# A change to a kernel

A Trainium2 kernel in raw Bass. Each change is traced through the code before it is run; then its result is given, and at the end why.

## The inputs

From the reference program:

~~~python
D_MODEL = 1024
BATCH = 1
SEQ = 512
DEPTH = 2
GRID_W = 64
CTX_LEN = 256
N_MIXERS = 2
N_FNET_LAYERS = (DEPTH + 1) // 2
N_RWKV_LAYERS = DEPTH // 2
N_VRES_LAYERS = N_RWKV_LAYERS - 1
FNET_GROUPS = 4
FNET_GROUP_DIM = D_MODEL // FNET_GROUPS
HEAD_SIZE = 64
N_HEADS = D_MODEL // HEAD_SIZE
D_DECAY_LORA = 64
D_AAA_LORA = 64
D_MV_LORA = 32
D_GATE_LORA = 128
N_DIRS = 2
N_EXPERTS = 16
D_EXPERT = 1024
CAPACITY_FACTOR = 2
NORM_EPS = 1e-6
LNX_EPS = 64e-5
HEAD_DIM = 64
N_GROUP_HEADS = 4
GROUP_WIDTH = N_GROUP_HEADS * HEAD_DIM
MIX_WIDTH = 4 * GROUP_WIDTH
MLA_Q_RANK = 256
MLA_KV_RANK = 128
MLA_NOPE = 64
MLA_ROPE = 32
MLA_V = 64
SWA_KV_HEADS = 2
SWA_WINDOW = 128
IDX_HEADS = 8
IDX_DIM = 32
DSA_TOPK = 256
FOX_HEADS = 4
D_FF = 4 * D_MODEL
ROPE_THETA = 10000.0
Q_BLOCK = 128
EPS = 1e-6
IN_WIDTH = sum(IN_SPLITS)
_drawn_inputs = setup_inputs
def setup_inputs(seed=0):
    out = dict(first_inputs(seed))
    for name, value in second_inputs(seed + 1).items():
        if name != "x":
            out[name + "_2"] = value
    return out
def setup_inputs(seed=0):
    import zlib
    import numpy as np
    out = dict(_drawn_inputs(seed))
    spreads = {}
    factors = {'ada_b': 3.033,
     'fnet_bo': 7.535,
     'rw_w1': 3.38,
     'rw_w2': 3.361,
     'rw_lnx_b': 8.0,
     'mla_q_norm_2': 8.0,
     'mla_kv_norm_2': 5.794,
     'swa_sinks_2': 8.0,
     'fox_b_f_2': 3.88}
    for name, (base, spread) in spreads.items():
        noise = np.random.default_rng([zlib.crc32(name.encode()), seed]).standard_normal(out[name].shape)
        drawn = base * np.exp(spread * noise) if base else spread * noise
        out[name] = __import__('jax').numpy.asarray(drawn.astype(out[name].dtype))
    for name, factor in factors.items():
        out[name] = (out[name] * factor).astype(out[name].dtype)
    return out
~~~

## The kernel

This version passes the check below. Parts that the changes do not touch are left out, as marked.

~~~python
import concourse.bass as bass
from concourse import mybir
from contextlib import ExitStack, contextmanager
import math
import numpy as np
D = 1024
KT = D // 128
NX, NC = 512, 256
NE = 16
CAPX, CAPC = 2 * NX // NE, 2 * NC // NE
FILL = CAPX + CAPC
HALF = 512
# ... lines 13 to 19 left out
HEADS = 4
# ... lines 21 to 167 left out
AT_BANK, AT_FREE = {}, {}
# ... lines 169 to 182 left out
class Steps:
    def __init__(self, order):
        self.order, self.last = order, 0
    def next(self, *name):
        at = place_in(self.order, name)
        n, self.last = at - self.last, at
# ... lines 189 to 194 left out
    def rest(self):
        n, self.last = len(self.order) - self.last, 0
# ... lines 197 to 201 left out
    def at(self, more=0):
        v = self.n + more
        for i, per in self.loops:
            v = i * per + v
        return v
# ... lines 207 to 239 left out
class Side:
    def __init__(self, eng, K):
        self.eng, self.K = eng, K
        self.t = {k: Tally() for k in ("slab", "filled", "fed", "asked", "answered", "nd", "na", "np", "more")}
        self.bank, self.width = 0, 8
        self.doubled = False
    def add(self, name):
        self.t[name].n += 1
        return 1
# ... lines 249 to 254 left out
    def reuses(self):
        return self.bank >= self.width
    def reused(self):
        return self.t["filled"].at(1 - self.width)
    def next_bank(self):
        self.bank += 1
        return self.K.banks[(self.bank - 1) % self.width]
# ... lines 262 to 273 left out
        at = self.slot()
# ... lines 275 to 278 left out
        first = {k: t.n for k, t in self.t.items()}
# ... lines 280 to 290 left out
def build(nc, slabs_d, vecs_d, tabs1_d, tabs2_d, aux_d, lora_d, x_d, ctx_d, out_d, kv_d):
# ... lines 292 to 296 left out
    with stack:
        def sb(name, shape):
            return stack.enter_context(nc.sbuf_tensor(name, shape, f32))
        def sem(name):
            return stack.enter_context(nc.semaphore(name))
        ring = [sb(f"ring{s}", [128, KT, HALF]) for s in range(RING)]
        resx, resc = sb("resx", [128, KT, NX]), sb("resc", [128, KT, NC])
        hx, hc = sb("hx", [128, KT, NX]), sb("hc", [128, KT, NC])
# ... lines 305 to 310 left out
        P = [stack.enter_context(nc.psum_tensor(f"bank{i}", [128, 512], f32)) for i in range(8)]
        slab_loaded = [sem(f"slab_loaded{s}") for s in range(2 * RING)]
        at_pe, at_dve, at_act, pe_steps = (sem(n) for n in ("at_pe", "at_dve", "at_act", "pe_steps"))
        rk_pe, rk_dve, rk_act, rk_pool = (sem(n) for n in ("rk_pe", "rk_dve", "rk_act", "rk_pool"))
# ... lines 315 to 320 stand in the diff
        tok_filled, tok_drained, rows_stored = (sem(n) for n in ("tok_filled", "tok_drained", "rows_stored"))
        index_summed, index_ready, gathered, pool_steps = (sem(n) for n in ("index_summed", "index_ready", "gathered", "pool_steps"))
        slab_used, filled, drained, fed, mix_used = (sem(n) for n in ("slab_used", "filled", "drained", "fed", "mix_used"))
        asked, answered, tables_loaded, aux_loaded, stored = (sem(n) for n in ("asked", "answered", "tables_loaded", "aux_loaded", "stored"))
# ... lines 325 to 341 left out
        ident, ones, headones = tab("ident"), tab("ones"), tab("headones")
# ... lines 343 to 350 left out
        segx = (resx, hx, NX, 0)
        segc = (resc, hc, NC, 1)
        sqx, sqc = cut(work, 0, KT, NX), cut(work, KT * NX, KT, NC)
        rstd = cut(work, KT * (NX + NC), NX + NC)
        sqx0, sqc0 = cut(work, 8192, KT, NX), cut(work, 8192 + KT * NX, KT, NC)
        sqx3 = cut(work, 8192, KT, NX)
# ... lines 357 to 375 left out
        FN_TILES = [(hx, 0, 128, AE, 0), (hx, 128, 128, AE, 1), (hx, 257, 128, AO, 0), (hx, 385, 127, AO, 1),
# ... lines 377 to 410 left out
        Rx, o = cut(work, 0, KT + 2, NX), (KT + 1) * NX
# ... lines 412 to 499 left out
        of, rows_b = o2, {}
# ... lines 501 to 503 left out
        sum_down = [cut(work, of + 1024 * i, 8, 128) for i in range(4)]
# ... lines 505 to 519 left out
        def down_weights(w):
            w = w[:, :, :].rearrange("p a b -> p (a b)").rearrange("p (a b) -> p a b", a=16)
            return {f"a{i + 1}{k + 1}": w[:, k:16:2, 128 * i:128 * i + 128] for i in range(2) for k in range(2)}
        sq2 = cut(work, o2, KT, NX)
# ... lines 524 to 541 left out
        lows, sums, esink = ([cut(hcf, o + at + HEADS * j, HEADS) for j in range(2)] for at in (0, 8, 16))
        rstd2 = PT[:, 0, :]
        OT = hx
# ... lines 545 to 567 left out
        def ex_count(order, l, i, name, first=0):
# ... lines 569 to 595 left out
        def _(sp):
# ... lines 597 to 605 left out
            def single(first, last, apart):
                for n in range(first, last):
                    sp.wait_ge(slab_used, n + 1 - apart)
                    load(n + RING)
            def experts(l, first, apart):
                ahead = RING if l == 0 else 2 * RING
                others = {1: ("act", "g0"), 3: ("dve", "hid0"), 5: ("act", "g1"), 7: ("dve", "hid1"), 10: ("dve", "ys0"), 11: ("dve", "ys1")}
                def pair(i, last=False):
                    by_pe = 0
                    for q in range(12):
# ... lines 616 to 627 left out
                        elif not last or q < 9:
# ... lines 629 to 679 left out
        def _(pe):
            me = Side(pe, K)
            t = me.t
            def mm(out, lhsT, rhs, k, n):
                return pe.matmul(out, lhsT, rhs, start=(k == 0), stop=(k == n - 1))
            def square_sum(k, parts):
                pe.wait_ge(norm_act, me.next("na"))
                for sq, b, n in parts:
# ... lines 688 to 693 stand in the diff
                pe.wait_ge(norm_act, me.t["na"].at(k + 1 - KT))
            def transposed(parts):
                if me.reuses():
                    pe.wait_ge(drained, me.reused())
                b = me.next_bank()
# ... lines 699 to 727 stand in the diff
            def ada_slab(n):
                pe.wait_ge(slab_loaded[me.slot()], me.landed())
                w = me.next_slab()
# ... lines 731 to 752 left out
            for k in range(KT):
                square_sum(k, [(sqx0, P[6], NX), (sqc0, P[7], NC)])
            me.t["na"].n += 1 + KT
            me.t["nd"].n += KT
            with me.loop("ada", ADA_SLABS // RING - 1):
                for n in range(RING):
                    pe.wait_ge(drained, me.t["filled"].at(1 - RING))
                    ada_slab(n)
            pe.wait_ge(fed, me.next("fed"))
            pe.wait_ge(drained, me.first_bank())
# ... lines 763 to 767 left out
            pe.wait_ge(drained, me.first_bank())
# ... lines 769 to 774 left out
            for pair in range(2):
                for i, (src, at, n, part, _) in enumerate(FN_TILES):
                    if me.reuses():
                        pe.wait_ge(drained, me.reused())
# ... lines 779 to 790 left out
            pe.wait_ge(drained, me.first_bank())
# ... lines 792 to 798 left out
            for g in range(4):
                for part in range(2):
                    if me.reuses():
                        pe.wait_ge(drained, me.reused())
# ... lines 803 to 809 left out
            pe.wait_ge(drained, me.reused())
            even(me.next_bank(), lambda a: a.rearrange("p (g f) -> p g f", g=4)[:, :, 128])
            pe.wait_ge(fed, me.next("fed"))
            pe.wait_ge(drained, me.first_bank())
            me.width = 6
            me.t["slab"].n += 2
            for f in range(KT):
                if f % 4 == 0:
                    pe.wait_ge(norm_pool, 3 + f // 4)
                for part in range(2):
                    if me.reuses():
                        pe.wait_ge(drained, me.reused())
# ... lines 822 to 824 left out
                        m = mm(b[:, 0:n], wsum[part][:, 4 * (f // 4) + g, 128 * (f % 4):128 * (f % 4) + 128], (FE, FO)[part][:, g, :], g, 5 - part)
                        if f == 4 and part == 1 and g == 0:
                            m.then_inc(slab_used, 3)
# ... lines 828 to 836 stand in the diff
                W = NX + NC * ctx
                me.t["nd"].n += 2 * KT
                me.t["na"].n += 1 + KT
                pe.wait_ge(drained, me.first_bank())
# ... lines 841 to 843 left out
                def htile(k, tt):
                    return hx[:, k, tt * 128:(tt + 1) * 128] if tt < 4 else hc[:, k, (tt - 4) * 128:(tt - 3) * 128]
                for k in range(KT):
                    shifted(k)
                    m = mm(P[0][0:NE, :], router[:, l, k, :], hx[:, k, :], k, KT)
# ... lines 849 to 861 left out
                for tt in range(tiles):
# ... lines 863 to 874 left out
                for j in range(4, 2 * tiles):
# ... lines 876 to 885 left out
                pe.wait_ge(tok_drained, 12 * l + 2 * tiles)
                pe.wait_ge(drained, me.first_bank())
# ... lines 888 to 901 left out
                with me.loop("expert_ctx" if ctx else "expert", NE // 2) as i:
# ... lines 903 to 935 left out
                    def turned(h):
# ... lines 937 to 1065 left out
            def banks(p, *name, after=()):
# ... lines 1067 to 1069 left out
                for engine in ("dve", "act", "pool"):
                    order = {"dve": RK_DVE, "act": RK_ACT, "pool": RK_POOL}[engine]
                    last = max(((-step[1], place_in(order, step[2:])) for step in list(after) + freed if step[0] == engine), default=None)
                    if last:
                        pe.wait_ge(*rk_done(engine, p + last[0], *order[last[1] - 1]))
# ... lines 1075 to 1160 left out
            def other_term(outs, d, b, q, part):
                c = GC * b + q
                if part == 0:
                    return heads2(outs[0][:, q * CH:(q + 1) * CH], BK[d][:, c, CH:128], Vt[:, c, :], first=q == 0, last=False, across=True)
                return heads2(outs[1][:, q * CH:(q + 1) * CH], Vt[:, c, :], QK[d][:, c - GC, :], first=q == 0, last=False, across=True)
# ... lines 1166 to 1180 left out
            def chunk_sums(p, d, b, beside=None):
# ... lines 1182 to 1185 left out
                for q, c in enumerate(chunks(b)):
                    m = heads2(outs[0][:, q * CH:(q + 1) * CH], BK[d][:, c, 0:CH], WU[:, c, CH:128], first=False, last=q == GC - 1)
# ... lines 1188 to 1190 left out
                if b:
                    for q, c in enumerate(chunks(b)):
                        m = heads2(outs[1][:, q * CH:(q + 1) * CH], WU[:, c, CH:128], QB[d][:, c - GC, :], first=False, last=q == GC - 1)
# ... lines 1194 to 1206 left out
            for p in range(KT):
                for d in range(2):
# ... lines 1209 to 1217 left out
                    for l in range(1, 6):
# ... lines 1219 to 1223 left out
                        if (d, l) == (1, 1):
                            head_sums(p, "var", sqs, "act", ("sq",))
# ... lines 1226 to 1249 left out
                chain(KT, 1, j)
            head_sums(KT, "mean", Y, "dve", ("yf", 1))
            head_sums(KT, "var", sqs, "act", ("sq",))
# ... lines 1253 to 1259 stand in the diff
                    square_sum(k, [(sq2, b, NX)])
                me.t["na"].n += 1
                me.t["nd"].n += KT
            me.t["na"].n -= 1
            def at_ready(l, *name, after=()):
                for engine, order in (("dve", AT_DVE), ("act", AT_ACT)):
                    last = max((place_in(order, step[1:]) for step in list(after) + AT_FREE.get(name, []) if step[0] == engine), default=0)
                    if last:
                        pe.wait_ge(*at_done(engine, l, *order[last - 1]))
# ... lines 1269 to 1273 left out
            with me.loop("layer", 2) as l:
                ak = Steps(AT_PE)
                def product(name, w, c0):
                    out = at_ready(l, "x", name)
                    for k in range(KT):
                        m = mm(out[:, :], w[:, k, c0:c0 + 128], hx[:, k, :], k, KT)
                    m.then_inc(at_pe, ak.one("x", name))
                def by_token(out, w, c0, n, tt):
                    for k in range(KT):
                        m = mm(out, hx[:, k, tt * 128:(tt + 1) * 128], w[:, k, c0:c0 + n], k, KT)
# ... lines 1284 to 1326 left out
                def turned(u, h):
# ... lines 1328 to 1342 left out
                def turned_rows(u):
                    out = at_ready(l, "OT", u, after=[("dve", "ev", u)])
                    for j in range(2):
                        m = pe.transpose(out[:, j * 128:(j + 1) * 128], rowsO[:, j * 128:(j + 1) * 128], ident)
                    m.then_inc(at_pe, ak.one("OT", u))
                me.t["na"].n += 1
                me.t["nd"].n += KT
                pe.wait_ge(drained, me.first_bank())
# ... lines 1351 to 1374 left out
                for j, tiles in enumerate(((0, 1), (2,))):
                    out = at_ready(l, "ss", j, after=[("act", "x", "ackv")])
                    for k, f in enumerate(tiles):
                        m = mm(out[:, :], ones, S[:, f, :], k, len(tiles))
# ... lines 1379 to 1434 left out
                for u in range(len(ATTENTION)):
                    more = u + 1 < len(ATTENTION)
                    turned(u, 0)
                    turned(u, 1)
# ... lines 1439 to 1443 left out
                    turned(u, 2)
                    times_values(u, 1)
                    turned(u, 3)
# ... lines 1447 to 1449 left out
                    times_values(u, 3).then_inc(at_pe, ak.one("A", u))
                turned_rows(len(ATTENTION) - 1)
# ... lines 1452 to 1462 stand in the diff
                            if each:
                                each(k)
                            m = mm(ff_result(n, name), left[:, k, :], right[:, k, :], k, count)
                            if name == "p3" and k == 0 and last:
                                m.then_inc(slab_used, 1)
                        return m
                    def summed(step):
                        pe.wait_ge(ff_pool, l * (4 * FF) + (4 * n + step))
                        if turned:
                            pe.wait_ge(ff_turned, l * 4 + step)
                    if n >= 2:
                        pe.wait_ge(ff_drained, l * FF + (n - 1))
                    term("p1", a["a11"], b["b11"], ready and ready(0))
                    term("p2", a["a12"], b["b21"], ready and ready(1))
                    summed(1)
                    if made is not None:
                        pe.wait_ge(ff_made, made)
# ... lines 1480 to 1487 stand in the diff
                        pe.wait_ge(ff_turned, l * 4 + 4)
                    if n >= 1:
                        pe.wait_ge(ff_act, l * (2 * FF) + 2 * n)
                    term("p4", a["a22"], b["t4"])
                    pe.wait_ge(ff_pool, l * (4 * FF) + (4 * n + 4))
                    term("p3", sums[3], b["b22"]).then_inc(ff_pe, 1)
                def input_ready(half):
                    return lambda k: scaled(4 * half + k)
                for c in range(2):
                    for sl in range(4):
                        pe.wait_ge(slab_loaded[me.slot()], me.landed())
                        w = me.next_slab()
                        for q in range(2):
                            first = (c, sl, q) == (0, 0, 0)
                            block_of(12 * c + 2 * sl + q, up_weights(w, q), [z[q] for z in sum_up], h_b,
                                     ready=input_ready if first else None, turned=first, last=q == 1)
                    for j in range(4):
                        pe.wait_ge(slab_loaded[me.slot()], me.landed())
# ... lines 1506 to 1518 stand in the diff
            me = Side(act, K)
            t = me.t
            def tile_square(k, segs, wait=True):
                if wait:
                    act.wait_ge(norm_dve, me.next("nd"))
                for res, sq in segs:
                    m = act.activation(sq[:, k, :], res[:, k, :], ACT.Square)
                m.then_inc(norm_act, me.add("na"))
            def tile_squares(segs, wait=True):
                for k in range(KT):
                    tile_square(k, segs, wait)
            def root(root, parts):
                act.wait_ge(norm_pe, me.next("np"))
                at = 0
                for b, n in parts:
                    act.activation(root[:, at:at + n], b[:, 0:n], ACT.Ln, bias=tiny, scale=1.0 / D)
                    at += n
                act.drain()
                act.activation(root[:, 0:at], root[:, 0:at], ACT.Exp, scale=-0.5).then_inc(norm_act, me.add("na"))
            def shifts(segs, l, which):
                for k in range(KT):
                    act.wait_ge(norm_dve, me.next("nd"))
                    for h, j in segs:
                        m = act.activation(h[:, k, :], h[:, k, :], ACT.Identity, bias=mod[:, l, 3 * which, k, j:j + 1])
                    m.then_inc(norm_act, me.add("na"))
            both = [(resx, sqx), (resc, sqc)]
# ... lines 1545 to 1549 left out
            root(rstd, [(P[6], NX), (P[7], NC)])
            act.wait_ge(norm_pool, 2)
            act.wait_ge(asked, me.next("asked"))
            for k in range(KT):
                act.activation(hx[:, k, 0:256], hx[:, k, 0:256], ACT.Identity, bias=mod[:, 0, 0, k, 0:1], scale=ghalf[:, k, 0:1])
                act.activation(hx[:, k, 257:512], hx[:, k, 257:512], ACT.Copy, scale=ghalf[:, k, 0:1]).then_inc(norm_act, me.add("na"))
            me.t["nd"].n += KT
# ... lines 1557 to 1561 left out
            root(rstd, [(P[6], NX), (P[7], NC)])
            shifts([(hx, 0), (hc, 1)], 0, 1)
# ... lines 1564 to 1566 left out
            def moe(l, ctx):
                tiles = 6 if ctx else 4
                act.wait_ge(asked, me.next("asked"))
                act.activation(aff[:, 0:tiles, :], aff[:, 0:tiles, :], ACT.Exp)
                act.drain().then_inc(answered, me.add("answered"))
                for j in range(2 * tiles):
# ... lines 1573 to 1579 left out
                if ctx:
                    act.wait_ge(tok_drained, 2 * tiles)
                    for tt in range(tiles):
# ... lines 1583 to 1586 left out
                with me.loop("expert_ctx" if ctx else "expert", NE // 2) as i:
# ... lines 1588 to 1593 left out
                    def turned(h):
# ... lines 1595 to 1604 left out
                    turned(0)
                    turned(1)
# ... lines 1607 to 1615 left out
            root(rstd, [(P[6], NX), (P[7], NC)])
            act.wait_ge(late_ready, 1)
            shifts([(hx, 0), (hc, 1)], 1, 0)
# ... lines 1619 to 1628 left out
            for what, half in WIDE:
                for b, m4, at, n in wide(what, half):
                    f = 4 * half + m4
                    dst = Rx[:, 1 + f, :] if what == "r" else {"k": Kst, "v": Vst}[what][:, f, at:at + n]
# ... lines 1633 to 1673 left out
            def squares(p):
                act.wait_ge(*rk_done("dve", p, "cen"))
                act.activation(sqs, Yc, ACT.Square).then_inc(rk_act, rk.next("sq"))
# ... lines 1677 to 1740 left out
                assert rk.rest() == 0
            squares(KT)
            variance_logs(KT)
# ... lines 1744 to 1750 stand in the diff
            act.wait_ge(asked, me.next("asked"))
            act.dma_start(tabs2, tabs2_d).then_inc(tables_loaded, 16)
            tile_squares([(resx, sq2)])
            root(rstd2, [(P[0], NX)])
            tile_squares([(resx, sq2)])
            with me.loop("layer", 2) as l:
                root(rstd2, [(P[7], NX)])
                me.t["nd"].n += KT
# ... lines 1759 to 1779 left out
                def exponentials(u, pair):
                    v, i = ATTENTION[u]
                    n = span(v, i)[1] - span(v, i)[0]
                    for h in pair:
# ... lines 1784 to 1787 left out
                        act.activation(S[:, h, 0:n], at_bank("L", u, h)[:, 0:n], ACT.Exp, bias=low, scale=-1.0, accum_out=sums[u % 2][:, h:h + 1])
# ... lines 1789 to 1795 left out
                def rows_back(u):
                    v, i = ATTENTION[u]
                    j = 2 * VARIANTS_OUT.index(v)
                    act.wait_ge(*at_done("pe", l, "OT", u))
                    act.activation(OT[:, j:j + 2, 128 * i:128 * i + 128], at_bank("OT", u)[:, 0:256].rearrange("p (a n) -> p a n", a=2),
# ... lines 1801 to 1816 left out
                act.activation(S[:, 0:2, :], S[:, 0:2, :], ACT.Exp, scale=-0.5).then_inc(at_act, ak.one("root"))
# ... lines 1818 to 1847 left out
                    weights_back(u, 3)
                    if more:
                        exponentials(u + 1, (2, 3))
# ... lines 1851 to 1857 stand in the diff
                        for k in (2 * (n - FF + 3), 2 * (n - FF + 3) + 1):
                            tile_square(k, [(resx, hx)])
                    act.wait_ge(ff_pe, l * FF + (n + 1))
# ... lines 1861 to 1864 left out
                for k in (KT - 2, KT - 1):
                    tile_square(k, [(resx, hx)])
            root(rstd2, [(P[7], NX)])
            for k in range(KT):
                act.wait_ge(norm_dve, me.next("nd"))
                act.dma_start(out_d[128 * k:128 * k + 128, :], hx[:, k, :]).then_inc(stored, 16)
            act.wait_ge(stored, 16 * KT)
        @block.vector
        def _(v):
# ... lines 1874 to 1888 left out
            def rooted():
                me.t["na"].n += KT + 1
                v.wait_ge(norm_act, me.t["na"].at())
            def scaled(segs, root, gain):
                for k in range(KT):
                    at = 0
                    for res, h, n, j in segs:
                        m = v.scalar_tensor_tensor(h[:, k, :], res[:, k, :], gain(k, j), root[:, at:at + n], ALU.mult, ALU.mult)
                        at += n
                    m.then_inc(norm_dve, me.add("nd"))
# ... lines 1899 to 1905 left out
            for n in range(RING):
                v.wait_ge(filled, me.next("filled"))
                v.tensor_copy(adarow[:, n * 128:(n + 1) * 128], P[n][:, 0:128])
                v.drain().then_inc(drained, 1)
            with me.loop("ada", ADA_SLABS // RING - 1) as i:
                for n in range(RING):
# ... lines 1912 to 1914 left out
                    v.drain().then_inc(drained, 1)
            v.drain().then_inc(fed, me.add("fed"))
            me.first_bank()
            for n in range(0, ADA_SLABS, 4):
# ... lines 1919 to 1922 left out
                v.drain().then_inc(drained, 1)
# ... lines 1924 to 1932 left out
            me.t["na"].n += 1 + 2 * KT
# ... lines 1934 to 1936 left out
            for k in range(KT):
                v.tensor_scalar(hc[:, k, 0:128], hc[:, k, 0:128], ghalf[:, k, 1:2], mod[:, 0, 0, k, 1:2], ALU.mult, ALU.add)
                v.tensor_scalar(hc[:, k, 129:256], hc[:, k, 129:256], ghalf[:, k, 1:2], None, ALU.mult).then_inc(norm_dve, me.add("nd"))
            me.first_bank()
            for pair in range(2):
                for _, _, n, part, j in FN_TILES:
# ... lines 1943 to 1946 left out
                    v.tensor_copy(dst, b[0:n, 0:w]).then_inc(drained, 1)
            v.drain().then_inc(fed, me.add("fed"))
            me.first_bank()
            for g in range(4):
                for dst, n in ((FE, 386), (FO, 382)):
                    v.wait_ge(filled, me.next("filled"))
                    b = me.next_bank()
                    v.tensor_copy(dst[:, g, :], b[:, 0:n]).then_inc(drained, 1)
            v.wait_ge(filled, me.next("filled"))
            v.tensor_copy(FM[0:4, :], me.next_bank()[0:4, 0:386]).then_inc(drained, 1)
            v.drain().then_inc(fed, me.add("fed"))
            me.first_bank()
            me.width = 6
            v.wait_ge(answered, me.next("answered"))
            for f in range(KT):
                for part in range(2):
                    v.wait_ge(filled, me.next("filled"))
                    b = me.next_bank()
                    for res, n, j, at in ((resx, NX, 0, 0), (resc, NC, 1, (257, 255)[part])):
                        half = n // 2
                        first, last = res[:, f, part:half + 1 - part], res[:, f, n - 1:half:-1]
# ... lines 1968 to 1970 left out
                        m = v.scalar_tensor_tensor(last, far, (mod[:, 0, 2, f, j:j + 1], ngate[:, f, j:j + 1])[part], last, ALU.mult, ALU.add)
                    m.then_inc(drained, 1)
                    d = v.drain()
                d.then_inc(norm_dve, me.add("nd"))
            me.width = 8
            def moe(l, ctx):
                tiles = 6 if ctx else 4
                W = NX + NC * ctx
                segs = [segx, segc] if ctx else [segx]
# ... lines 1980 to 1982 left out
                scaled(segs, rstd, modulated(l, 1))
# ... lines 1984 to 1993 left out
                v.drain().then_inc(drained, 1)
# ... lines 1995 to 2002 left out
                v.drain().then_inc(drained, 1)
# ... lines 2004 to 2013 left out
                v.drain().then_inc(drained, 1)
                if ctx:
                    v.wait_ge(filled, me.next("filled"))
                    v.tensor_copy(left[32:rows, 0:NC], P[0][32:rows, 0:NC])
                    v.drain().then_inc(drained, 1)
# ... lines 2019 to 2033 left out
                for b, first, n in ((P[7], 0, 4), (P[0], 4, 2))[:1 + ctx]:
                    v.wait_ge(filled, me.next("filled"))
                    v.tensor_copy(stok[:, first:first + n, 0:NE], b[:, 0:n * NE].rearrange("p (t e) -> p t e", e=NE)).then_inc(drained, 1)
# ... lines 2037 to 2099 left out
            v.drain().then_inc(norm_dve, KT)
# ... lines 2101 to 2125 left out
            for k in range(KT):
                v.wait_ge(norm_act, me.t["na"].at(k + 1 - KT))
# ... lines 2128 to 2259 left out
            for z in (Y, Rx[:, 0, :], lnx, lnxn, pp, bonus, lw, Yc, sqs, Zs, ETs):
# ... lines 2261 to 2320 left out
            normed(KT)
            with_bonus(KT)
            gated(KT)
# ... lines 2324 to 2333 stand in the diff
            v.drain().then_inc(norm_dve, KT)
            me.t["nd"].n += KT
            rooted()
            scaled([(resx, resx, NX, 0)], rstd2, lambda k, j: vec("final_g")[:, k:k + 1])
            with me.loop("layer", 2) as l:
# ... lines 2339 to 2380 left out
                def rows_out(u):
                    v.wait_ge(*at_done("act", l, "exp", u, HEADS - 1))
                    if ATTENTION[u][0] == "swa":
                        tt(sums[u % 2], sums[u % 2], esink[u % 2], ALU.add)
                        v.drain()
                    v.reciprocal(sums[u % 2], sums[u % 2])
                    v.drain()
                    v.wait_ge(*at_done("pe", l, "A", u))
                    v.tensor_tensor(rowsO.rearrange("p (h n) -> p h n", h=HEADS), at_bank("A", u)[:, 0:256].rearrange("p (h n) -> p h n", h=HEADS),
                                    bc(sums[u % 2].unsqueeze(2), 128, HEADS, 64), ALU.mult).then_inc(at_dve, ak.one("ev", u))
# ... lines 2391 to 2395 left out
                segs = [(resx, hx, NX, 0)]
                rooted()
                scaled(segs, rstd2, lambda k, j: pv[:, k:k + 1])
# ... lines 2399 to 2422 left out
                v.wait_ge(*at_done("act", l, "root"))
# ... lines 2424 to 2465 left out
                    rows_out(u)
                    if u == 3:
                        hidden(3)
# ... lines 2469 to 2478 stand in the diff
                me.first_bank()
                v.drain()
                v.tensor_tensor(h_t["t3"], hx[:, 4:8, 256:512], hx[:, 0:4, 256:512], ALU.subtract).then_inc(ff_turned, 1)
                v.drain()
                v.tensor_tensor(h_t["t1"], hx[:, 0:4, 256:512], hx[:, 0:4, 0:256], ALU.subtract).then_inc(ff_turned, 1)
                v.drain()
                v.tensor_tensor(h_t["t2"], hx[:, 4:8, 256:512], h_t["t1"], ALU.subtract).then_inc(ff_turned, 1)
                v.drain()
                v.tensor_tensor(h_t["t4"], h_t["t2"], hx[:, 4:8, 0:256], ALU.subtract).then_inc(ff_turned, 1)
# ... lines 2488 to 2507 left out
                for c in range(2):
                    for i in range(8):
                        b11, b21, b22, t1, t2, t3, t4 = (rows_b[name][:, i, :] for name in RB)
# ... lines 2511 to 2521 left out
                    for j in range(4):
                        near, far = slice(0, 256), slice(256, 512)
                        combined(12 * c + 8 + j, lambda: plus(resx[:, 2 * j, near], c11, resx[:, 2 * j, near]))
                        for k, half, part in ((2 * j, far, c12), (2 * j + 1, near, c21), (2 * j + 1, far, c22)):
                            m = plus(resx[:, k, half], part, resx[:, k, half])
                            if c and half == far:
                                m.then_inc(norm_dve, me.add("nd"))
                        v.drain()
            rooted()
            scaled([(resx, hx, NX, 0)], rstd2, lambda k, j: vec("final2")[:, k:k + 1])
        @block.gpsimd
        def _(pool):
            me = Side(pool, K)
            pool.wait_ge(norm_act, KT + 1)
            for res, u, n, at in ((resx, ux, NX, 0), (resc, uc, NC, NX)):
                pool.tensor_tensor(u, res[:, :, :], rstd[:, at:at + n].unsqueeze(1).to_broadcast([128, KT, n]), ALU.mult)
            pool.drain()
            for u, h, n, j in ((ux, hx, NX, 0), (uc, hc, NC, 1)):
# ... lines 2540 to 2549 left out
            for half in range(2):
                pool.wait_ge(slab_loaded[me.slot()], me.landed())
# ... lines 2552 to 2557 stand in the diff
                pool.sem_inc(pool_steps)
                pool.indirect_dma_start(rowsx, None, rows_d, bass.IndirectOffsetOnAxis(index[:, 0:1], 0)).then_inc(gathered, 16)
# ... lines 2560 to 2579 left out
            rk.last = len(RK_POOL) - 2
# ... lines 2581 to 2583 left out
            for p in range(KT):
                for d in range(2):
# ... lines 2586 to 2599 left out
                                pool.drain()
                                m = pool.tensor_tensor(XT[:, cs_, :], NL[:, cs_, :], eye2.unsqueeze(1).to_broadcast([128, GC, CH]), ALU.add)
                            m.then_inc(rk_pool, rk.one("nl", d, l, b))
# ... lines 2603 to 2611 stand in the diff
                    pool.drain()
                    pool.tensor_tensor(s2, s1, a["a11"], ALU.subtract).then_inc(ff_pool, 1)
                    pool.drain()
                    pool.tensor_tensor(s4, a["a12"], s2, ALU.subtract).then_inc(ff_pool, 1)
                for c in range(2):
                    for sl in range(4):
                        pool.wait_ge(slab_loaded[me.slot()], me.landed())
                        w = me.next_slab()
                        for q in range(2):
# ... lines 2621 to 2625 left out
                            sums(up_weights(w, q), *(z[q] for z in sum_up))
                    for j in range(4):
                        n = 12 * c + 8 + j
                        pool.wait_ge(slab_loaded[me.slot()], me.landed())
# ... lines 2630 to 2635 stand in the diff
    f = np.float32
    p = np.arange(128)
    t1 = {}
    t1["ident"] = np.eye(128)
    t1["ones"] = np.ones((128, 128))
# ... lines 2641 to 2658 left out
        half = d // 2
# ... lines 2660 to 2676 left out
    first = np.zeros((128, 4096))
    def put(name, a, w):
        lo = FN[name][0]
        for j, at in enumerate(range(0, a.shape[0], 128)):
            part = a[at:at + 128]
            first[0:part.shape[0], lo + j * w:lo + j * w + w] = part
    def angles(rows, cols, n):
        return 2 * np.pi * (np.outer(rows, cols) % n) / n
    put("C", np.cos(angles(np.arange(256), np.arange(129), 256)), 129)
    put("S", np.sin(angles(np.arange(256), np.arange(128), 256)), 128)
    for name, T, at in (("x", 512, 0), ("c", 256, 257)):
        half = T // 2
# ... lines 2689 to 2694 left out
def lay_out(i):
# ... lines 2696 to 2700 left out
    def add(w):
        nonlocal n
        k, cols = w.shape
        for c in range(0, cols, 512):
            part = w[:, c:c + 512]
            slabs[n].reshape(128, 8, 512)[:, 0:k // 128, 0:part.shape[1]] = part.reshape(k // 128, 128, -1).transpose(1, 0, 2)
            n += 1
# ... lines 2708 to 2745 left out
    cols = [np.arange(e - s, e) for s, e in zip(sizes, ends)]
    (acq, ackv, akr, bq, bk, bv, cq, ck, cv, cqi, cki, cw, dq, dk, dv, df) = cols
# ... lines 2748 to 2772 left out
    def tiles(v):
# ... lines 2774 to 2776 left out
    parts = {
# ... lines 2778 to 2804 left out
~~~

## The check

Each version is built for the chip and then run in the instruction-level simulator with its race detector on. The run must end, and the outputs must be finite and agree with the reference within bounds. A version can fail by a data race, a semaphore race, a deadlock, NaN or inf, wrong values, a read of memory that it has not written, or a refusal by the build. The simulator fills memory that was never written with NaN and refuses most reads of bytes that still belong to an earlier tile. The race detector takes semaphore waits and drains, with what follows from them, as order. Queue order serves between TensorE's matmuls and transposes, except in the row-tile case below; on another engine it does not order a compute instruction's write after an earlier compute instruction's read, whatever the distance. It also counts as data races, when nothing orders them, two engines on one PSUM bank and 32-partition quadrant, reads included; two matmuls from different row tiles of one tiling mode into one bank and quadrant; and two Pool instructions in which different Q7 cores both read or both write the same 16 partitions, the cores being counted from each operand's start partition. A wait on an engine's compute instruction covers its earlier compute instructions. Most reads of SBUF or PSUM bytes last written under another tensor's name are refused, padding included.

## Change 1, to the kernel above

~~~diff
--- before.py
+++ after.py
@@ -315,6 +315,7 @@
         kv_staged, kv_stored, k_loaded, v_loaded, g_loaded = (sem(n) for n in ("kv_staged", "kv_stored", "k_loaded", "v_loaded", "g_loaded"))
         ex_filled, ex_drained, ex_drained_act = (sem(n) for n in ("ex_filled", "ex_drained", "ex_drained_act"))
         norm_dve, norm_act, norm_pe, norm_pool = (sem(n) for n in ("norm_dve", "norm_act", "norm_pe", "norm_pool"))
+        squares_added = sem("squares_added")
         late_summed, late_copied, late_turned, late_placed, late_ready = (sem(n) for n in ("late_summed", "late_copied", "late_turned", "late_placed", "late_ready"))
         mix_filled, mix_drained = sem("mix_filled"), sem("mix_drained")
         ff_pe, ff_act, ff_drained, ff_made, ff_pool, ff_turned = (sem(n) for n in ("ff_pe", "ff_act", "ff_drained", "ff_made", "ff_pool", "ff_turned"))
@@ -688,6 +689,17 @@
                     m = mm(b[:, 0:n], ones, sq[:, k, 0:n], k, KT)
                 if k == KT - 1:
                     m.then_inc(norm_pe, me.add("np"))
+            def added_squares(n, parts):
+                pe.wait_ge(squares_added, n)
+                for sq, b, cols in parts:
+                    mm(b[:, 0:cols], ones, sq[:, 0, 0:cols], 0, 2)
+            def last_squares(tiles, parts):
+                for k in tiles:
+                    pe.wait_ge(norm_act, me.t["na"].at(k + 1))
+                    for sq, b, cols in parts:
+                        m = pe.matmul(b[:, 0:cols], ones, sq[:, k, 0:cols], start=False, stop=(k == KT - 1))
+                m.then_inc(norm_pe, me.add("np"))
+                me.t["na"].n += KT
             def scaled(k):
                 pe.wait_ge(norm_dve, me.t["nd"].at(k + 1 - KT))
             def shifted(k):
@@ -699,29 +711,25 @@
                 for in_, rows, at in parts:
                     m = pe.transpose(b[0:in_.shape[1], at:at + rows], in_, ident[0:rows, 0:rows])
                 m.then_inc(filled, me.add("filled"))
-            def dense(segs, first=None, then=None):
+            def dense(segs, first=None, again=None):
                 pe.wait_ge(slab_loaded[me.slot()], me.landed())
                 w = me.next_slab()
                 for j in range(4):
                     for h, n in segs:
                         if me.reuses():
-                            pe.wait_ge(drained, me.reused())
+                            pe.wait_ge(*(again or (drained, me.reused())))
                         b = me.next_bank()
                         for k in range(KT):
                             if first and j == 0:
                                 first(k)
                             m = mm(b[:, 0:n], w[:, k, j * 128:(j + 1) * 128], h[:, k, :], k, KT)
                         m.then_inc(filled, me.add("filled"))
-                    if then:
-                        then(j)
                 pe.drain().then_inc(slab_used, 1)
-            def dense_summed(segs, parts):
-                def lagged(j):
-                    if 4 * half + j:
-                        square_sum(4 * half + j - 1, parts)
+            def dense_summed(segs, parts, n):
                 for half in range(2):
-                    dense(segs, then=lagged)
-                square_sum(KT - 1, parts)
+                    dense(segs, again=(norm_dve, me.t["nd"].at(1)))
+                added_squares(n, parts)
+                last_squares([KT - 1], parts)
             pe.wait_ge(tables_loaded, 64)
             pe.wait_ge(answered, 1)
             pe.wait_ge(fed, me.next("fed"))
@@ -828,9 +836,8 @@
                     if part == 0:
                         m = mm(b[:, 0:n], w128[0:4, 128 * f:128 * f + 128], FM[0:4, :], 4, 5)
                     m.then_inc(filled, me.add("filled"))
-                if f:
-                    square_sum(f - 1, [(sqx, P[6], NX), (sqc, P[7], NC)])
-            square_sum(KT - 1, [(sqx, P[6], NX), (sqc, P[7], NC)])
+            added_squares(1, [(sqx, P[6], NX), (sqc, P[7], NC)])
+            last_squares([KT - 1], [(sqx, P[6], NX), (sqc, P[7], NC)])
             me.width = 8
             def moe(l, ctx):
                 tiles = 6 if ctx else 4
@@ -1253,7 +1260,9 @@
             gate_product(KT)
             pe.wait_ge(*rk_done("dve", KT, "res"))
             me.first_bank()
-            dense_summed([(Rx[:, 1:KT + 1, :], NX)], [(sqx3, P[0], NX)])
+            me.width = 7
+            dense_summed([(Rx[:, 1:KT + 1, :], NX)], [(sqx3, P[7], NX)], 2)
+            me.width = 8
             moe(1, False)
             for b in (P[0], P[7]):
                 for k in range(KT):
@@ -1452,11 +1461,13 @@
                 assert ak.rest() == 0
                 pe.wait_ge(*at_done("act", l, "ot", len(ATTENTION) - 1))
                 me.first_bank()
-                dense_summed([(OT, NX)], [(sq2, P[0], NX)])
+                me.width = 7
+                dense_summed([(OT, NX)], [(sq2, P[7], NX)], l * 2 + 3)
+                me.width = 8
                 me.t["na"].n += 1
                 me.t["nd"].n += 2 * KT
                 pe.wait_ge(drained, me.first_bank())
-                def block_of(n, a, sums, b, ready=None, turned=None, made=None, between=None, last=True):
+                def block_of(n, a, sums, b, ready=None, turned=None, made=None, last=True):
                     def term(name, left, right, each=None):
                         count = left.shape[1]
                         for k in range(count):
@@ -1480,8 +1491,6 @@
                     term("p7", sums[2], b["t3"])
                     summed(2)
                     term("p5", sums[0], b["t1"])
-                    if between:
-                        between()
                     summed(3)
                     term("p6", sums[1], b["t2"])
                     if turned:
@@ -1506,13 +1515,9 @@
                         w = me.next_slab()
                         def rows_ready(second):
                             return lambda k: pe.wait_ge(ff_made, l * 48 + (24 * c + 3 * k + 1 + second))
-                        def tiles_summed():
-                            for k in (2 * j - 2, 2 * j - 1):
-                                square_sum(k, [(hx, P[7], NX)])
-                        block_of(12 * c + 8 + j, down_weights(w), sum_down, rows_b, ready=rows_ready if j == 0 else None, made=l * 48 + (24 * c + 24) if j == 0 else None,
-                                 between=tiles_summed if c and j else None)
-                for k in (KT - 2, KT - 1):
-                    square_sum(k, [(hx, P[7], NX)])
+                        block_of(12 * c + 8 + j, down_weights(w), sum_down, rows_b, ready=rows_ready if j == 0 else None, made=l * 48 + (24 * c + 24) if j == 0 else None)
+                added_squares(l * 2 + 4, [(hx, P[7], NX)])
+                last_squares([KT - 2, KT - 1], [(hx, P[7], NX)])
                 me.t["nd"].n += KT
         @block.scalar
         def _(act):
@@ -1744,7 +1749,7 @@
             variance_roots(KT)
             affine(KT)
             tile_squares([(resx, sqx3)])
-            root(rstd, [(P[0], NX)])
+            root(rstd, [(P[7], NX)])
             act.wait_ge(late_ready, 2)
             shifts([(hx, 0)], 1, 1)
             moe(1, False)
@@ -1851,7 +1856,7 @@
                 rows_back(len(ATTENTION) - 1)
                 assert ak.rest() == 0
                 tile_squares([(resx, sq2)])
-                root(rstd2, [(P[0], NX)])
+                root(rstd2, [(P[7], NX)])
                 me.t["nd"].n += KT
                 for n in range(FF):
                     if n > FF - 4:
@@ -2324,10 +2329,12 @@
             v.wait_ge(*rk_done("pool", KT - 1, "qm", 0, 2))
             v.drain().then_inc(slab_used, 2)
             me.first_bank()
+            me.width = 7
             for f in range(KT):
                 v.wait_ge(filled, me.next("filled"))
                 b = me.next_bank()
                 v.scalar_tensor_tensor(resx[:, f, :], b[:, :], mod[:, 1, 2, f, 0:1], resx[:, f, :], ALU.mult, ALU.add).then_inc(norm_dve, me.add("nd"))
+            me.width = 8
             v.drain().then_inc(drained, KT)
             moe(1, False)
             v.drain().then_inc(asked, me.add("asked"))
@@ -2469,10 +2476,12 @@
                 assert ak.rest() == 0
                 v.wait_ge(*at_done("act", l, "ot", len(ATTENTION) - 1))
                 me.first_bank()
+                me.width = 7
                 for f in range(KT):
                     v.wait_ge(filled, me.next("filled"))
                     b = me.next_bank()
                     v.tensor_tensor(resx[:, f, :], resx[:, f, :], b[:, :], ALU.add).then_inc(norm_dve, me.add("nd"))
+                me.width = 8
                 v.drain().then_inc(drained, KT)
                 rooted()
                 scaled(segs, rstd2, lambda k, j: pv[:, 8 + k:9 + k])
@@ -2552,6 +2561,16 @@
                 w = me.next_slab()
                 pool.tensor_tensor(wsum[0][:, 4 * half:4 * half + 4, :], w[:, 0:4, :], w[:, 4:8, :], ALU.add)
                 pool.tensor_tensor(wsum[1][:, 4 * half:4 * half + 4, :], w[:, 0:4, :], w[:, 4:8, :], ALU.subtract).then_inc(norm_pool, 1)
+            def squares_summed(tiles, parts):
+                for k in tiles:
+                    if k > 1:
+                        pool.drain()
+                    pool.wait_ge(norm_act, me.t["na"].at(k + 1))
+                    for sq in parts:
+                        m = pool.tensor_tensor(sq[:, 0, :], sq[:, 0, :], sq[:, k, :], ALU.add)
+                return m
+            me.t["na"].n = 1 + 2 * KT
+            squares_summed(range(1, KT - 1), [sqx, sqc]).then_inc(squares_added, 1)
             pool.wait_ge(rows_stored, 96)
             with pool.Fori(0, NE // 2) as i:
                 pool.wait_ge(index_ready, i + 1)
@@ -2603,9 +2622,15 @@
                     masked_scores(p, 1 - d, 1)
                     masked_scores(p, 1 - d, 2)
                 assert rk.rest() == 0
+            me.t["na"].n = 3 * (1 + 2 * KT)
+            squares_summed(range(1, KT - 1), [sqx3]).then_inc(squares_added, 1)
             me.t["slab"].n = SLABS - 2 * LAYER_SLABS - NE * EXPERT_SLABS // 2
+            me.t["na"].n += 2 * (1 + 2 * KT)
             with me.loop("layer", 2) as l:
                 me.t["slab"].n += 8
+                me.t["na"].n += 1
+                squares_summed(range(1, KT - 1), [sq2]).then_inc(squares_added, 1)
+                me.t["na"].n += KT + 1
                 def sums(a, s1, s2, s3, s4):
                     pool.tensor_tensor(s3, a["a11"], a["a21"], ALU.subtract).then_inc(ff_pool, 1)
                     pool.tensor_tensor(s1, a["a21"], a["a22"], ALU.add).then_inc(ff_pool, 1)
@@ -2630,6 +2655,10 @@
                         w = me.next_slab()
                         pool.wait_ge(ff_pe, l * FF + n)
                         sums(down_weights(w), *sum_down)
+                        if c and j:
+                            m = squares_summed([k for k in (2 * j - 2, 2 * j - 1) if k], [hx])
+                m.then_inc(squares_added, 1)
+                me.t["na"].n += KT
         if K.wrong:
             raise ValueError(f"counts of the loops: {sorted(K.wrong)}")
 def shape_tables():
~~~

### Trace

**1. Diff by hunk.**
- Semaphore `squares_added` is new.
- PE gains `added_squares` (ones × `sq[:, 0]`, start) and `last_squares` (remaining tiles, `start=False`).
- `dense` loses `then` and gains `again`. `dense_summed` now sums after both halves.
- FNet: the per-tile `square_sum` calls go. P6/P7 take one added tile plus tile 7.
- RWKV and attention dense: PE width 7, squares in P[7], counts 2 and `l * 2 + 3`.
- `block_of` loses `between`. The FF sum comes at the end of the layer, count `l * 2 + 4`, tiles 6 and 7.
- ACT: two `root` calls read P[7] instead of P[0].
- DVE: width 7 around the two residual loops.
- Pool: `squares_summed` adds tiles into tile 0 of sqx/sqc, sqx3, sq2 and hx.

**2. Values of `squares_added`.** Pool increments once in FNet (1), once after RWKV (2), then twice per layer (3, 4, 5, 6). PE waits for 1, 2, then `l * 2 + 3` = 3, 5 and `l * 2 + 4` = 4, 6. Only Pool increments it, so no other increment can meet a wait.

**3. norm_act before the layers.** ACT gives 8 squares, 1 root and 8 tile scalings, 17 in all. Pool sets `1 + 2 * KT` = 17, and the FNet squares bring 18 to 25. For k=1 Pool waits for 19, which covers tile 0 as well; for k=6 it waits for 24. PE holds 8, then `+= 1 + KT`, so 17; `last_squares([7])` waits for 25 and then adds 8. The FNet norm ends at 34 and the RWKV input norm at 51. Pool sets `3 * 17` = 51, so sqx3's squares are 52 to 59.

**4. norm_act in the layers.** After RWKV's norm the count is 68. ACT then runs squares (8), root (1), squares (8): 85. Pool adds `2 * 17` to 51, also 85. In the loop ACT's `root` makes 86. Pool adds 1, so its k=1 wait is 88 and k=6 is 93. It then adds 9 (95), where the FF squares begin, and 8 at the end. Per trip Pool has 1+9+8 = 18, PE 1+8+1+8 = 18, ACT 1+8+1+8 = 18. The loop body that scales tallies is left out, but 18 agrees on all three engines.

**5. Does each tile get summed once?** FNet and the dense phases: tile 0 plus 1..6 on Pool, 7 on PE. FF: j=1 gives `[k for k in (0, 1) if k]` = [1]; j=2 gives 2, 3; j=3 gives 4, 5; PE takes 6, 7. Tile 0 is the accumulator. The sum covers 0..7 exactly once.

**6. Pool's running sum.** Each add reads what the preceding add wrote at `sq[:, 0, :]`. `if k > 1: pool.drain()` stands before the adds of every tile but the first. At k=2 of FF block j=2 the add of j=1 lies before the drain. The k=1 add reads only ACT's data. sqx and sqc do not share bytes. Operands are f32 in SBUF on all 128 partitions, legal for Pool, and every core stays in its own 16 partitions.

**7. Tile 0: Pool's write against PE's read.** PE reads `sq[:, 0]` only after `squares_added`, attached to the last add; for FF, `m` is j=3's k=5 add. Tiles 6 and 7 are never written by Pool, and PE waits for their squares through `at(k + 1)`. Is tile 0 rewritten too early? The next writers follow `rooted()` or ACT's root, which follows `norm_pe`, which PE raises after waiting for Pool. That chain also orders DVE's writes to hx in the next norm.

**8. Accumulation groups.** `mm(..., 0, 2)` gives start true, stop false; then `start=False`. In FNet P6 and P7 each get their own start. The dense matmuls end before the start in P[7], and FF blocks did not use P[7], since the old code kept its open sum there. The Trainium skill's PSUM page says a first matmul clears the bits of its whole bank and quadrants; nothing else starts in these banks during the sums.

**9. Width 7 and bank 0.** f=0..6 go to P0..P6. At f=7 `reuses()` is 7 >= 7 and the bank is P0. PE waits `(norm_dve, me.t["nd"].at(1))`. DVE attaches `norm_dve` to the read of `b[:, :]`, so the first residual increment means P0 is read. DVE's width is also 7, so its f=7 reads P0 after `filled`.

Is PE's nd right? In the layer PE adds KT (scaled), stands at dense, adds 2·KT, then KT: 32 a trip. DVE gives 8+8+8 and 2 per j × 4 = 8: 32. At dense only the first 8 are counted, so `at(1)` is residual tile 0. For RWKV, the later additions (2·KT in moe, KT per sum) match DVE's residual 8, scaled 8, drain KT and scaled 8. Some count lines between are left out, but FF's `scaled` waits rest on the same tally.

**10. P[7] reader against other users.** ACT's `root` reads P[7] after `norm_pe`; DVE reads only P0..P6 in that phase, so ACT and DVE never meet on a bank. Earlier users of P[7] were already ordered before dense, whose f=7 once wrote it. Next writers: moe starts after `shifted(k)`, which follows the root's increment; FF starts after `scaled`, which follows `rooted()`. FF's own sum into P[7] comes later on PE.

**11. Could Pool's new waits close a cycle?** FNet: its squares need DVE's residuals, PE's products and wsum, and wsum stands before the wait on Pool. RWKV: Pool's last rk work precedes the wait. Layer: Pool waits for sq2 before any FF sums, and dense needs no FF sums. FF, n=FF-3 (j=1): Pool issues sums first, then waits for squares 0 and 1. ACT does these before `ff_pe` of n+1, and they need DVE's block FF-4, which is complete from PE's side once Pool has passed `ff_pe, l * FF + n`. The last trip, n=FF-1, needs block FF-2 in the same way. No cycle.

**12. Removed waits.** `square_sum`'s per-tile `norm_act` waits protected its own reads; `last_squares` keeps tile 7's (in FF those of tiles 6 and 7) and Pool keeps the rest. Could Pool's `sums` outrun PE's late read of sq2[0]? The placement of `sum_up` and lines 2621 to 2625 are left out. Printed lines show no overlap.

**13. Weighing.** No fault found. The riskiest new access is dense's f=7 write into P0 while DVE evacuates banks; the `norm_dve` wait at `nd.at(1)` closes it. Next is Pool's in-place write of tile 0 in hx, closed by `squares_added`. Remaining doubt lies in the hidden loop tallies and the layout of `work`. The version is expected to pass.

Verdict before the run: it passes the check (chance of passing: 85 in 100).

### Result

The version passed the check. It also gave the right result on a Trainium2 chip.

## Why change 1 passed

A near version deadlocked:

~~~text
DeadlockException: Deadlock detected!
simulate(): machine quiescent with 42 timeline(s) still parked — deadlock:
  core 0 I-17575: parked on SemWait { wait: SyncWait { sync_type: semaphore, id: 149, ant_name: Some("drained"), wait_mode: sem_ge_imm, wait_value: Some(61), wait_reg: None }, receive_overhead_ns: 29 }
  core 0 I-23306: parked on SemWait { wait: SyncWait { sync_type: semaphore, id: 122, ant_name: Some("norm_dve"), wait_mode: sem_ge_imm, wait_value: Some(48), wait_reg: None }, receive_overhead_ns: 8 }
[cut]
~~~

From that version to this one (the hunks that bear on the fault; 2 others are left out):

~~~diff
--- before.py
+++ after.py
@@ -712,5 +712,5 @@
                     m = pe.transpose(b[0:in_.shape[1], at:at + rows], in_, ident[0:rows, 0:rows])
                 m.then_inc(filled, me.add("filled"))
-            def dense(segs, first=None, then=None):
+            def dense(segs, first=None, again=None):
                 pe.wait_ge(slab_loaded[me.slot()], me.landed())
                 w = me.next_slab()
@@ -718,5 +718,5 @@
                     for h, n in segs:
                         if me.reuses():
-                            pe.wait_ge(drained, me.reused())
+                            pe.wait_ge(*(again or (drained, me.reused())))
                         b = me.next_bank()
                         for k in range(KT):
@@ -725,10 +725,8 @@
                             m = mm(b[:, 0:n], w[:, k, j * 128:(j + 1) * 128], h[:, k, :], k, KT)
                         m.then_inc(filled, me.add("filled"))
-                    if then:
-                        then(j)
                 pe.drain().then_inc(slab_used, 1)
             def dense_summed(segs, parts, n):
                 for half in range(2):
-                    dense(segs)
+                    dense(segs, again=(norm_dve, me.t["nd"].at(1)))
                 added_squares(n, parts)
                 last_squares([KT - 1], parts)
@@ -2332,8 +2330,10 @@
             v.drain().then_inc(slab_used, 2)
             me.first_bank()
+            me.width = 7
             for f in range(KT):
                 v.wait_ge(filled, me.next("filled"))
                 b = me.next_bank()
                 v.scalar_tensor_tensor(resx[:, f, :], b[:, :], mod[:, 1, 2, f, 0:1], resx[:, f, :], ALU.mult, ALU.add).then_inc(norm_dve, me.add("nd"))
+            me.width = 8
             v.drain().then_inc(drained, KT)
             moe(1, False)
@@ -2477,8 +2477,10 @@
                 v.wait_ge(*at_done("act", l, "ot", len(ATTENTION) - 1))
                 me.first_bank()
+                me.width = 7
                 for f in range(KT):
                     v.wait_ge(filled, me.next("filled"))
                     b = me.next_bank()
                     v.tensor_tensor(resx[:, f, :], resx[:, f, :], b[:, :], ALU.add).then_inc(norm_dve, me.add("nd"))
+                me.width = 8
                 v.drain().then_inc(drained, KT)
                 rooted()
~~~

The tightest place is `dense` with width 7. Eight residual tiles share seven banks, so at f=7 `reuses()` is 7 >= 7 and PE must know that P0 has been read.

The vector engine adds to `drained` only once, by `v.drain().then_inc(drained, KT)`, after all eight tiles. It adds to `norm_dve` after each tile. The wait `again=(norm_dve, me.t["nd"].at(1))` is therefore met by the first residual read of P0, while the vector engine goes on to wait for the eighth `filled`. Width 7 on the vector side makes that eighth read come from P0, the bank PE wrote.

The near version kept `pe.wait_ge(drained, me.reused())` at this place. PE waited for an increment that follows the eighth tile, and the vector engine waited for that tile from PE: a cycle. The message shows a wait on `drained` for 61, likely PE's in the RWKV dense, and one on `norm_dve` for 48. The printed increments, with eight for the RWKV input norm read from ACT's `shifts` waits, give 40 before that residual loop, so 48 is its eighth tile, which never came; likely ACT's `tile_square`. The vector width of 8 in that version would also have read P7 at f=7 (not run past the deadlock).

The deciding rule comes from the code: a wait must not need an increment placed after its own result.

The trace in hindsight. The forecast was right. Step 9 decided it: PE reuses P0 at f=7, the first `norm_dve` increment of the residual loop proves the read, and the vector width of 7 matches. It did not spell out that `drained` rises only after the loop, which is what the near version's deadlock shows. Steps 3 and 4 recount correctly to 51, 85 and 18 a trip. Steps 4, 8 and 9 leaned on left-out tallies or bank lists, and step 12 on the unseen layout of `work`. The pass settles the doubts about the loop tallies and the layout for the simulator, and the chip run gave the right result.

To carry over. When a change gives a loop fewer banks than it has tiles, check that the new reuse wait is met by an increment inside the consumer's loop, not by one issued after it, and that both engines rotate over the same width.
